# A change to a kernel

A Trainium2 kernel in Tile for eight cores. Each change is traced through the code before it is run; then its result is given, and at the end why.

## The inputs

From the reference program:

~~~python
D_MODEL = 1024
BATCH = 1
SEQ = 2048
DEPTH = 1
SB_HEADS = 8
SB_HEAD_DIM = 64
SB_WIDTH = SB_HEADS * SB_HEAD_DIM
SB_BLOCK = 128
HG_HEADS = 4
HG_HEAD_DIM = 128
HG_WIDTH = HG_HEADS * HG_HEAD_DIM
HG_CHUNK = 64
CONV_WIDTH = 512
CONV_K = 3
N_BRANCH = 3
IN_COLS = 4 * SB_WIDTH + 4 * HG_WIDTH + 4 * CONV_WIDTH + N_BRANCH * D_MODEL
LN_EPS = 1e-5
RMS_EPS = 1e-6
kernel_name = "hybrid_sb_hgrn2_shortconv_deepnorm"
_drawn_inputs = setup_float32
def setup_float32(seed: int = 0) -> dict:
    key = jax.random.key(0)
    ks = jax.random.split(key, 12)
    beta = (8.0 * DEPTH) ** -0.25
    def nrm(k, shape, scale):
        return jax.random.normal(k, shape, jnp.float32) * scale
    return {
        "x": nrm(ks[0], (BATCH, SEQ, D_MODEL), 1.0),
        "c": nrm(ks[1], (BATCH, D_MODEL), 1.0),
        "w_mod": nrm(ks[2], (DEPTH, D_MODEL, 3 * D_MODEL), 0.2 * D_MODEL ** -0.5),
        "b_mod": nrm(ks[3], (DEPTH, 3 * D_MODEL), 0.01),
        "w_in": nrm(ks[4], (DEPTH, D_MODEL, IN_COLS), D_MODEL ** -0.5),
        "conv_w": nrm(ks[5], (DEPTH, CONV_K, CONV_WIDTH), CONV_K ** -0.5),
        "hgrn_norm_w": 1.0 + nrm(ks[6], (DEPTH, HG_HEAD_DIM), 0.02),
        "lower_bounds": nrm(ks[7], (DEPTH, HG_WIDTH), 0.1),
        "w_branch": nrm(ks[8], (DEPTH, N_BRANCH, SB_WIDTH, D_MODEL), beta * SB_WIDTH ** -0.5),
        "w_out": nrm(ks[9], (DEPTH, D_MODEL, D_MODEL), beta * D_MODEL ** -0.5),
        "ln_g": 1.0 + nrm(ks[10], (DEPTH, D_MODEL), 0.02),
        "ln_b": nrm(ks[11], (DEPTH, D_MODEL), 0.02),
    }
def setup_float32(seed=0):
    import zlib
    import numpy as np
    out = dict(_drawn_inputs(seed))
    spreads = {}
    factors = {'b_mod': 8.0, 'hgrn_norm_w': 8.0, 'ln_g': 2.922, 'ln_b': 2.83}
    for name, (base, spread) in spreads.items():
        noise = np.random.default_rng([zlib.crc32(name.encode()), seed]).standard_normal(out[name].shape)
        drawn = base * np.exp(spread * noise) if base else spread * noise
        out[name] = jnp.asarray(drawn.astype(out[name].dtype))
    for name, factor in factors.items():
        out[name] = (out[name] * factor).astype(out[name].dtype)
    return out
def setup_inputs():
    return {k: jnp.asarray(v).astype(jnp.bfloat16) for k, v in setup_float32(0).items()}
~~~

## The kernel

This version passes the check below.

~~~python
import numpy as np
import ml_dtypes
from contextlib import ExitStack
import concourse.bass as bass
from concourse import mybir
from concourse.libnrt import PhysicalAddress, get_dma_mask_from_physical, logical_to_physical_core_id
from concourse.kernels.custom_comms.mesh import tile_mesh_allgather_device, tile_mesh_alltoall_device
BF = mybir.dt.bfloat16
F32 = mybir.dt.float32
U8 = mybir.dt.uint8
ACT = mybir.ActivationFunctionType
ALU = mybir.AluOpType
ALL = ("core_a", "core_b", "hbm")
GROUPS = [list(range(8))]
LN_EPS = 1e-5
RMS_EPS = 1e-6
ALPHA = 2.0 ** 0.25
def input_shard_spec():
    return {"w_mod": (None, None, ALL), "b_mod": (None, ALL)}
def kernel(tc, ins, outs):
    nc = tc.nc
    out = outs[0]
    P = 128
    x, c, w_in = ins["x"], ins["c"], ins["w_in"]
    bf = ml_dtypes.bfloat16
    si = np.arange(P)[:, None]
    ti = np.arange(P)[None, :]
    ident_np = (si == ti).astype(np.float32)
    ntri_np = -(si >= ti).astype(np.float32)
    nones_np = -np.ones((P, P), np.float32)
    mb_np = np.where(si >= ti, -30000.0, 0.0).astype(np.float32)
    ones_np = np.ones((P, P), np.float32)
    cst_np = np.concatenate([ident_np, ntri_np, nones_np, mb_np, ones_np], axis=1).astype(bf)
    cst_d = nc.inline_tensor(cst_np, name="cst_tab")
    msk_d = nc.inline_tensor((si <= ti).astype(np.uint8), name="msk_tab")
    pc_np = np.zeros((8, P, 2), np.float32)
    for r in range(8):
        pc_np[r, :, 0] = r % 2
        pc_np[r, :, 1] = 0.0 if r == 0 else 1.0
    pc_d = nc.inline_tensor(pc_np, name="pc_tab")
    nosync = mybir.DependencyInfo(mybir.DependencyClass.NoSync, mybir.DependencyReason.DATA)
    phase = {"load": nc.scalar.preload_act_table_set("natural_log_exp_and_others"), "since": []}
    def new_phase(set_name):
        ld = nc.scalar.preload_act_table_set(set_name)
        for i in phase["since"]:
            tc.add_manual_dep(ld.ins, i.name, nosync, reason="act table phase")
        phase["load"], phase["since"] = ld, []
    def act(*a, **kw):
        i = nc.scalar.activation(*a, **kw)
        tc.add_manual_dep(i.ins, phase["load"].ins.name, nosync, reason="act table phase")
        phase["since"].append(i.ins)
        return i
    sync = mybir.DependencyInfo(mybir.DependencyClass.Sync, mybir.DependencyReason.DATA)
    es = ExitStack()
    with es:
        per = es.enter_context(tc.sbuf_pool(name="per", bufs=1))
        ps_mm = es.enter_context(tc.psum_pool(name="ps_mm", bufs=3))
        ps_h = es.enter_context(tc.psum_pool(name="ps_h", bufs=1))
        ps_z = es.enter_context(tc.psum_pool(name="ps_z", bufs=4))
        wrk = es.enter_context(tc.sbuf_pool(name="wrk", bufs=3))
        wst = es.enter_context(tc.sbuf_pool(name="wst", bufs=5))
        hgs = ExitStack()
        hg1 = hgs.enter_context(tc.sbuf_pool(name="hg1", bufs=1))
        ears = ExitStack()
        ear = ears.enter_context(tc.sbuf_pool(name="ear", bufs=1))
        xo = per.tile([P, 2, 1024], BF, name="xo")
        wmod = ear.tile([P, 8, 384], BF, name="wmod")
        cst = per.tile([P, 5, P], BF, name="cst")
        prm = per.tile([13, P], BF, name="prm")
        cT = per.tile([P, 8], BF, name="cT")
        bmod = per.tile([1, 384], BF, name="bmod")
        one = per.tile([1, 1], BF, name="one")
        nc.vector.memset(one[:], 1.0)
        nc.sync.dma_start(out=wmod[:], in_=ins["w_mod"][0, :, :].rearrange("(p k) n -> p k n", p=P))
        pid = nc.sync.partition_id()
        nc.scalar.dma_start(out=cT[:], in_=c[0, :].rearrange("(p k) -> p k", p=P))
        nc.scalar.dma_start(out=bmod[:], in_=ins["b_mod"][:, :])
        for h in range(2):
            nc.sync.dma_start(out=xo[:, h, :], in_=x[0, bass.ds(pid * 128 + h * 1024, 128), :])
        nc.sync.dma_start(out=cst[:], in_=cst_d[:, :].rearrange("p (a b) -> p a b", a=5))
        nc.scalar.dma_start(out=prm[0:1, :], in_=ins["hgrn_norm_w"][:, :])
        nc.scalar.dma_start(out=prm[1:13, :], in_=ins["conv_w"][0, :, :].rearrange("k (a p) -> (k a) p", p=P))
        ident, ntri, nones, mb, ones = (cst[:, i, :] for i in range(5))
        def wchunk(src, k, after=None):
            t = wst.tile([P, 4096], BF, name="wst_t")
            v = t[:].rearrange("p (k n) -> p k n", k=k)
            d = nc.sync.dma_start(out=v, in_=src)
            if after is not None:
                tc.add_manual_dep(d.ins, after.ins.name, sync, reason="after the modulation exchange")
            return v
        def wcols(col, after=None):
            return wchunk(w_in[0, :, col:col + 512].rearrange("(k p) n -> p k n", p=P), 8, after)
        wq_t = wst.tile([P, 4096], BF, name="wst_t")
        wq = wq_t[:].rearrange("p (k n) -> p k n", k=8)
        wqs = w_in[0, :, 0:512].rearrange("(k p) n -> p k n", p=P)
        epsl = per.tile([P, 1], F32, name="epsl")
        nc.vector.memset(epsl[:], LN_EPS)
        epsr = per.tile([P, 1], F32, name="epsr")
        nc.vector.memset(epsr[:], RMS_EPS)
        modg = per.tile([P, 8, 3], F32, name="modg")
        qkr = per.tile([P, 8, 256], BF, name="qkr")
        vr = per.tile([P, 8, 128], BF, name="vr")
        shg = hg1.tile([P, 8, 3, 128], BF, name="shg")
        hgr = hg1.tile([P, 8, 384], BF, name="hgr")
        def ln_stats(src, n, after=None):
            st = wrk.tile([P, 2, 6], F32, name="bn_st")
            for j in range(2):
                i = nc.vector.bn_stats(out=st[0:n, j, :], in_=src[:, j * 512:(j + 1) * 512])
                if after is not None:
                    tc.add_manual_dep(i.ins, after.ins.name, nosync, reason="later on the same engine")
            mv = wrk.tile([P, 2], F32, name="bn_mv")
            nc.vector.bn_aggr(out=mv[0:n, :], in_=st[0:n, :, :])
            lv = wrk.tile([P, 1], F32, name="bn_lv")
            act(lv[0:n, :], mv[0:n, 1:2], ACT.Ln, bias=epsl[0:n, :])
            rs = wrk.tile([P, 1], F32, name="bn_rs")
            act(rs[0:n, :], lv[0:n, :], ACT.Exp, scale=-0.5)
            return mv, rs
        xn = ear.tile([P, 2, 1024], BF, name="xn")
        ptr = [ps_mm.tile([P, 4, 2, 128], BF, name="ps_tr", tag="mm") for _ in range(2)]
        cc1 = tc.collective(replica_groups=GROUPS, shared_outs=[modg[:], qkr[:], vr[:]], sems=3,
                            stream="early")
        with cc1 as cc:
            pm = ps_mm.tile([P, 3], F32, name="ps_mod", tag="mm")
            for j in range(3):
                nc.tensor.matmul(pm[:, j:j + 1], lhsT=bmod[:, j * 128:(j + 1) * 128], rhs=one[:], start=True,
                                 stop=False)
                for k in range(8):
                    lastm = nc.tensor.matmul(pm[:, j:j + 1], lhsT=wmod[:, k, j * 128:(j + 1) * 128], rhs=cT[:, k:k + 1],
                                             start=False, stop=(k == 7))
            warm = ps_h.tile([P, 512], F32, name="warm", tag="h")
            warm2 = ps_z.tile([P, 512], F32, name="ps_zt")
            for _ in range(8):
                r_ = _ % 2 * 64
                wm = nc.tensor.matmul((warm2 if r_ else warm)[:], lhsT=cst[r_:r_ + 64, 0, :], rhs=cst[r_:r_ + 64, 0:4, :], start=True, stop=True)
                tc.add_manual_dep(wm.ins, lastm.ins.name, nosync, reason="later on the same engine")
            mymod = per.tile([P, 3], F32, name="mymod")
            mym = nc.scalar.copy(out=mymod[:], in_=pm[:])
            inc = cc.remote_dma_broadcast_einops(modg[:], mymod[:], remote_sem=cc.sems[0], repeat="R p f -> S p R f")
            cc.wait_inc(cc.sems[0], inc, acquire=[modg[:]])
            for n in range(2):
                d = nc.sync.dma_start(out=wq[:, :, n * 256:n * 256 + 256], in_=wqs[:, :, n * 256:n * 256 + 256])
                tc.add_manual_dep(d.ins, mym.ins.name, sync, reason="after the modulation exchange")
            wk = wcols(512, mym)
            wv = wcols(1024, mym)
            whq = wcols(2048, mym)
            mv, rs = ln_stats(xo[:, 0, :], P)
            nc.vector.tensor_scalar(out=xn[:, 0, :], in0=xo[:, 0, :], scalar1=mv[:, 0:1], scalar2=rs[:],
                                    op0=ALU.subtract, op1=ALU.mult)
            for k in range(8):
                nc.tensor.transpose(ptr[k // 4][:, k % 4, 0, :], xn[:, 0, k * 128:(k + 1) * 128], ident)
            nc.tensor.matmul(warm[:], lhsT=ident, rhs=xn[:, 0, 0:512], start=True, stop=True)
            mv, rs = ln_stats(xo[:, 1, :], P)
            nc.vector.tensor_scalar(out=xn[:, 1, :], in0=xo[:, 1, :], scalar1=mv[:, 0:1], scalar2=rs[:],
                                    op0=ALU.subtract, op1=ALU.mult)
            for k in range(8):
                nc.tensor.transpose(ptr[k // 4][:, k % 4, 1, :], xn[:, 1, k * 128:(k + 1) * 128], ident)
            mod = per.tile([P, 24], F32, name="mod")
            nc.vector.tensor_copy(out=mod[:], in_=modg[:].rearrange("p r j -> p (r j)"))
            ops = per.tile([P, 8], F32, name="ops")
            nc.vector.tensor_scalar(out=ops[:], in0=mod[:, 8:16], scalar1=1.0, scalar2=None, op0=ALU.add)
            hc = per.tile([P, 2, 8, 130], BF, name="hc")
            for k in range(8):
                if k < 4:
                    nc.vector.tensor_scalar(out=hc[:, :, k, 2:130], in0=ptr[k // 4][:, k % 4], scalar1=ops[:, k:k + 1],
                                            scalar2=mod[:, k:k + 1], op0=ALU.mult, op1=ALU.add)
                else:
                    nc.scalar.activation(hc[:, :, k, 2:130], ptr[k // 4][:, k % 4], ACT.Identity, bias=mod[:, k:k + 1],
                        scale=ops[:, k:k + 1])
            def pair_mm(w, mp):
                ps = ps_mm.tile([P, 2, 2, 128], F32, name="ps_pr", tag="mm")
                for mi in range(2):
                    j = mp * 2 + mi
                    for k in (0, 4, 1, 2, 5, 3, 6, 7):
                        nc.tensor.matmul(ps[:, mi], lhsT=w[:, k, j * 128:(j + 1) * 128], rhs=hc[:, :, k, 2:130],
                                         start=(k == 0), stop=(k == 7))
                return ps
            def tok_mm(w, h):
                ps = ps_mm.tile([P, 512], F32, name="ps_tk", tag="mm")
                for k in range(8):
                    i = nc.tensor.matmul(ps[:], lhsT=hc[:, h, k, 2:130], rhs=w[:, k, :], start=(k == 0), stop=(k == 7))
                return ps, i
            KT = per.tile([P, 16, 128], BF, name="KT")
            nc.gpsimd.memset(KT[64:128], 0.0)
            vx = per.tile([P, 16, 65], BF, name="vx")
            nc.gpsimd.memset(vx[:, :, 64:65], 1.0)
            sgn = per.tile([P, 4], F32, name="sgn")
            for tb in range(4):
                nc.gpsimd.memset(sgn[:, tb:tb + 1], 2.0 * (tb % 2) - 1.0)
            sqk = ear.tile([P, 8, 256], BF, name="sqk")
            sqkv = sqk[:].rearrange("p (m hp) f -> p m hp f", hp=2)
            for mp in range(2):
                ps = pair_mm(wq, mp)
                for hp in range(2):
                    dst = sqkv[0:64, 2 * mp:2 * mp + 2, hp, :].rearrange("p m (h t) -> p m h t", h=2)
                    if hp == 0:
                        nc.vector.tensor_copy(out=dst, in_=ps[0:64])
                    else:
                        nc.scalar.activation(dst, ps[64:128], ACT.Copy)
            for mp in range(2):
                ps = pair_mm(wk, mp)
                for hp in range(2):
                    dst = sqkv[64:128, 2 * mp:2 * mp + 2, hp, :].rearrange("p m (h t) -> p m h t", h=2)
                    if hp == 0:
                        nc.vector.tensor_scalar(out=dst, in0=ps[0:64], scalar1=0.125, scalar2=None, op0=ALU.mult)
                    else:
                        lastk = nc.scalar.activation(dst, ps[64:128], ACT.Copy, scale=0.125)
            whf = wcols(2048 + 512, lastk)
            inc = cc.remote_dma_broadcast_einops(qkr[:], sqk[:], remote_sem=cc.sems[1],
                                                 rearrange="R P S F -> S P R F")
            cc.wait_inc(cc.sems[1], inc, acquire=[qkr[:]])
            sv = ear.tile([P, 8, 2, 64], BF, name="sv")
            for h in range(2):
                ps, lastt = tok_mm(wv, h)
                lastv = (nc.vector.tensor_copy if h == 0 else nc.scalar.copy)(
                    out=sv[:, :, h, :], in_=ps[:].rearrange("p (r f) -> p r f", r=8))
                if h == 0:
                    sv0 = lastv
            inc = cc.remote_dma_broadcast_einops(vr[:], sv[:].rearrange("p r h f -> p r (h f)"),
                                                 remote_sem=cc.sems[2], rearrange="R P S F -> S P R F")
            cc.wait_inc(cc.sems[2], inc, acquire=[vr[:]])
            whi = wcols(2048 + 1024, lastv)
        for h in range(2):
            nc.vector.tensor_copy(out=KT[0:64, h * 8:h * 8 + 8, :], in_=qkr[64:128, :, h * 128:(h + 1) * 128])
        for h in range(2):
            nc.gpsimd.tensor_copy(out=vx[:, h * 8:h * 8 + 8, 0:64], in_=vr[:, :, h * 64:(h + 1) * 64])
        xh = ear.tile([4, 1024], BF, name="xh")
        nc.sync.dma_start(out=xh[0:2, :], in_=x[0, bass.ds((pid * 128 + 2046) % 2048, 2), :])
        nc.sync.dma_start(out=xh[2:4, :], in_=x[0, bass.ds(pid * 128 + 1022, 2), :])
        pc = per.tile([P, 2], F32, name="pc")
        nc.sync.dma_start(out=pc[:], in_=pc_d[bass.ds(pid, 1), :, :].rearrange("o p b -> p (o b)"))
        msk = per.tile([P, P], U8, name="msk")
        nc.sync.dma_start(out=msk[:], in_=msk_d[:, :])
        pp = ps_h.tile([P, 13], BF, name="ps_t", tag="h")
        i = nc.tensor.transpose(pp[:], prm[:], ident[0:13, 0:13])
        tc.add_manual_dep(i.ins, lastt.ins.name, nosync, reason="later on the same engine")
        prmT = per.tile([P, 13], F32, name="prmT")
        i = nc.vector.tensor_copy(out=prmT[:], in_=pp[:])
        tc.add_manual_dep(i.ins, sv0.ins.name, nosync, reason="later on the same engine")
        xhn = ear.tile([4, 1024], BF, name="xhn")
        mv, rs = ln_stats(xh[:], 4, after=sv0)
        nc.vector.tensor_scalar(out=xhn[:], in0=xh[:], scalar1=mv[0:4, 0:1], scalar2=rs[0:4, :],
                                op0=ALU.subtract, op1=ALU.mult)
        pth = ps_h.tile([P, 8, 4], BF, name="ps_trh", tag="h")
        for k in range(8):
            nc.tensor.transpose(pth[:, k, :], xhn[:, k * 128:(k + 1) * 128], ident[0:4, 0:4])
        for h in range(2):
            hh = wrk.tile([P, 8, 2], F32, name="hh")
            nc.vector.tensor_mul(out=hh[:], in0=pth[:, :, 2 * h:2 * h + 2],
                                 in1=ops[:].unsqueeze(2).to_broadcast([P, 8, 2]))
            nc.vector.tensor_add(out=hc[:, h, :, 0:2], in0=hh[:],
                                 in1=mod[:, 0:8].unsqueeze(2).to_broadcast([P, 8, 2]))
        ears.close()
        hge = hgs.enter_context(tc.sbuf_pool(name="hge", bufs=1, reuse_waits="tile"))
        lng = per.tile([P, 1024], BF, name="lng")
        lnb = per.tile([P, 1024], BF, name="lnb")
        G = per.tile([P, 1024], BF, name="G")
        sza = per.tile([P, 4, 2, 128], BF, name="sza")
        szb = per.tile([P, 4, 2, 128], BF, name="szb")
        ycT = per.tile([P, 4, 2, 128], BF, name="ycT")
        gts = per.tile([P, 24, 2, 128], BF, name="gts")
        pu = per.tile([P, 4, 2, 130], BF, name="pu")
        late, st = {"wb": {}}, {}
        zcr = per.tile([P, 4, 2, 128], BF, name="zcr")
        accT = per.tile([P, 2, 8, 128], BF, name="accT")
        def halo_mm(w, j):
            ps = ps_mm.tile([P, 2, 130], F32, name="ps_halo", tag="mm")
            for k in range(8):
                nc.tensor.matmul(ps[:], lhsT=w[:, k, j * 128:(j + 1) * 128], rhs=hc[:, :, k, :],
                                 start=(k == 0), stop=(k == 7))
            return ps
        def sigmoid(src, dst):
            t = wrk.tile([P, 2, 2, 128], F32, name="sg_t", bufs=2)
            act(t[:], src, ACT.Exp, scale=-1.0)
            act(t[:], t[:], ACT.Ln, bias=1.0)
            act(dst, t[:], ACT.Exp, scale=-1.0)
        def hg_inputs():
            for mp in range(2):
                ps = pair_mm(whq, mp)
                src = ps[:].rearrange("p m h t -> p (m h) t")
                sgq = wrk.tile([P, 2, 2, 128], BF, name="sg")
                sigmoid(ps[:], sgq[:])
                nc.vector.tensor_mul(out=shg[:, 4 * mp:4 * mp + 4, 0, :], in0=src,
                                     in1=sgq[:].rearrange("p m h t -> p (m h) t"))
                yield 2.1
            for mp in range(2):
                ps = pair_mm(whf, mp)
                src = ps[:].rearrange("p m h t -> p (m h) t")
                nc.vector.tensor_copy(out=shg[:, 4 * mp:4 * mp + 4, 1, :], in_=src)
                yield 2.1
            shgv = shg[:].rearrange("p (m h) s f -> p m h s f", h=2)
            for h in range(2):
                ps, _ = tok_mm(whi, h)
                nc.vector.tensor_copy(out=shgv[:, :, h, 2, :], in_=ps[:].rearrange("p (m f) -> p m f", m=4))
                yield 2.1
            tile_mesh_alltoall_device(tc, hgr[:], shg[:].rearrange("p r s f -> p r (s f)"), replica_groups=GROUPS,
                                      stream="hg")
            st["hg_in"] = True
            tail_consts()
            yield 0.5
        def filler():
            for col, dst in ((1536, sza), (3584, szb)):
                w = wcols(col)
                for mp in range(2):
                    nc.vector.tensor_copy(out=dst[:, 2 * mp:2 * mp + 2], in_=pair_mm(w, mp)[:])
                    yield 2.1
            wpre, wu = wcols(4096), wcols(4096 + 1024)
            for j in range(4):
                a = halo_mm(wpre, j)
                pre = wrk.tile([P, 2, 130], F32, name="pre", bufs=2)
                nc.scalar.copy(out=pre[:], in_=a[:])
                b_ = halo_mm(wu, j)
                nc.vector.tensor_mul(out=pu[:, j], in0=b_[:], in1=pre[:])
                yield 2.2
            nc.vector.tensor_scalar(out=pu[:, :, 0, 0:2], in0=pu[:, :, 0, 0:2], scalar1=pc[:, 1:2], scalar2=None,
                                    op0=ALU.mult)
            wpost, wz = wcols(4096 + 512), wcols(4096 + 1536)
            for mp in range(2):
                cv = wrk.tile([P, 2, 2, 128], F32, name="cv", bufs=2)
                for ji in range(2):
                    j = mp * 2 + ji
                    nc.vector.tensor_scalar(out=cv[:, ji], in0=pu[:, j, :, 2:130],
                                            scalar1=prmT[:, 1 + 8 + j:1 + 9 + j], scalar2=None, op0=ALU.mult)
                    for kk in (1, 0):
                        nc.vector.scalar_tensor_tensor(out=cv[:, ji], in0=pu[:, j, :, kk:kk + 128],
                                                       scalar=prmT[:, 1 + 4 * kk + j:2 + 4 * kk + j], in1=cv[:, ji],
                                                       op0=ALU.mult, op1=ALU.add)
                a = pair_mm(wpost, mp)
                nc.vector.tensor_mul(out=cv[:], in0=a[:], in1=cv[:])
                yield 2.1
                a = pair_mm(wz, mp)
                nc.scalar.copy(out=zcr[:, 2 * mp:2 * mp + 2], in_=a[:])
                nc.vector.tensor_mul(out=ycT[:, 2 * mp:2 * mp + 2], in0=a[:], in1=cv[:])
                yield 2.1
            for ch in (4, 5, 2, 3):
                w = wcols(6144 + ch * 512)
                for mp in range(2):
                    ps = pair_mm(w, mp)
                    m_ = ch * 4 + mp * 2
                    ev = nc.vector.tensor_copy(out=gts[:, m_:m_ + 2], in_=ps[:])
                    yield 2.1
                if ch == 2:
                    late["wo"] = []
                    for n in range(2):
                        wo = per.tile([P, 8, 512], BF, name=f"wo{n}")
                        d = nc.sync.dma_start(out=wo[:], in_=ins["w_out"][0, :, n * 512:(n + 1) * 512].rearrange("(k p) n -> p k n", p=P))
                        tc.add_manual_dep(d.ins, st.get("sin", ev).ins.name, sync, reason="not ahead of the exchanges")
                        late["wo"].append(wo[:])
                    scale_wo()
            late["wga"] = [wcols(6144 + ch * 512) for ch in range(2)]
            for br in (2, 1, 0):
                late["wb"][br] = wchunk(ins["w_branch"][0, br].rearrange("(k p) n -> p k n", p=P), 4)
            while not st.get("hg_done"):
                yield 2
            lat = st["lat"] = es.enter_context(tc.sbuf_pool(name="lat", bufs=1, reuse_waits="tile"))
            st["ogt"] = []
            for hf in range(2):
                ogt = [lat.tile([P, 7, 512 >> hf], BF, name=f"ogt{hf}_{j}") for j in range(2 << hf)]
                for o in ogt:
                    nc.gpsimd.memset(o[:], 0.0)
                st["ogt"].append(ogt)
            sigmoids()
            for ch in range(2):
                for mp in range(2):
                    nc.vector.tensor_copy(out=gts[:, 4 * ch + 2 * mp:4 * ch + 2 * mp + 2], in_=pair_mm(late["wga"][ch], mp)[:])
            act(gts[:, 0:8], gts[:, 0:8], ACT.Sigmoid)
            new_phase("natural_log_exp_and_others")
            for hf in range(2):
                for _ in branch(2, hf):
                    pass
            yield 12.6
            pace[0] = 2.0
            st["last"] = True
            hgrn_gated()
            yield from branch(1, 0)
        def sigmoids():
            new_phase("sigmoid_and_others")
            S4 = [P, 4, 2, 128]
            sg = wrk.tile(S4, BF, name="sgl", bufs=2)
            act(sg[:], zcr[:], ACT.Sigmoid)
            nc.vector.tensor_mul(out=ycT[:], in0=ycT[:], in1=sg[:])
            act(gts[:, 16:24], gts[:, 16:24], ACT.Sigmoid)
            sg = wrk.tile(S4, BF, name="sgl", bufs=2)
            act(sg[:], szb[:], ACT.Sigmoid)
            nc.vector.tensor_scalar(out=szb[:], in0=szb[:], scalar1=prmT[:, 0:1], scalar2=None, op0=ALU.mult)
            nc.vector.tensor_mul(out=szb[:], in0=szb[:], in1=sg[:])
            act(gts[:, 8:16], gts[:, 8:16], ACT.Sigmoid)
            sg = wrk.tile(S4, BF, name="sgl", bufs=2)
            act(sg[:], sza[:], ACT.Sigmoid)
            nc.vector.tensor_mul(out=sza[:], in0=sza[:], in1=sg[:])
        ybr = per.tile([P, 8, 128], BF, name="ybr")
        def hgrn():
            h4 = hgr[:].rearrange("p r (s t) -> p r s t", s=3)
            qr, fr, vh = h4[:, :, 0, :], h4[:, :, 1, :], h4[:, :, 2, :]
            F3 = [P, 8, 128]
            ef = hge.tile(F3, F32, name="ef")
            act(ef[:], fr, ACT.Exp, scale=-1.0)
            nc.vector.tensor_scalar(out=ef[:], in0=ef[:], scalar1=1e18, scalar2=None, op0=ALU.min)
            lg = hge.tile(F3, F32, name="lg")
            act(lg[:], ef[:], ACT.Ln, bias=1.0)
            yield 0
            rstm = hge.tile(F3, BF, name="rstm")
            nc.gpsimd.memset(rstm[:], 1.0)
            nc.gpsimd.memset(rstm[:, :, 0:1], 0.0)
            b3 = hge.tile(F3, F32, name="b")
            nc.vector.tensor_tensor_scan(out=b3[:].rearrange("p c t -> p (c t)"),
                                         data0=rstm[:].rearrange("p c t -> p (c t)"),
                                         data1=lg[:].rearrange("p c t -> p (c t)"),
                                         initial=0.0, op0=ALU.mult, op1=ALU.add)
            b4 = b3[:].rearrange("p c (j t) -> p (c j) t", t=32)
            mids = b4[:, :, 15:16]
            yield 0
            act(ef[:], lg[:], ACT.Exp, scale=-1.0)
            kT = hge.tile(F3, BF, name="kT")
            nc.vector.tensor_scalar(out=kT[:], in0=ef[:], scalar1=-1.0, scalar2=1.0, op0=ALU.mult, op1=ALU.add)
            yield 0
            dt_ = lg
            d4 = dt_[:].rearrange("p c (j t) -> p (c j) t", t=32)
            nc.vector.tensor_tensor(out=d4, in0=mids.to_broadcast([P, 32, 32]), in1=b4, op=ALU.subtract)
            dq = ef
            nc.vector.tensor_scalar(out=dq[:], in0=dt_[:], scalar1=80.0, scalar2=None, op0=ALU.min)
            nc.vector.tensor_scalar(out=dt_[:], in0=dt_[:], scalar1=-80.0, scalar2=None, op0=ALU.max)
            qd = hge.tile(F3, BF, name="qd")
            act(qd[:], dq[:], ACT.Exp)
            nc.vector.tensor_mul(out=qd[:], in0=qd[:], in1=qr)
            yield 0
            kdd = hge.tile(F3, BF, name="kdd")
            act(kdd[:], dt_[:], ACT.Exp, scale=-1.0)
            nc.vector.tensor_mul(out=kdd[:], in0=kdd[:], in1=kT[:])
            yield 0
            m3 = b3[:].rearrange("p c (j t) -> p c j t", t=32)[:, :, :, 15]
            fx = hge.tile([P, 8, 6, 4], F32, name="fx")
            nc.gpsimd.memset(fx[:], 0.0)
            for i in range(1, 4):
                nc.vector.tensor_tensor(out=fx[:, :, i, 0:i], in0=m3[:, :, 0:i],
                                        in1=m3[:, :, i:i + 1].to_broadcast([P, 8, i]), op=ALU.subtract)
            nc.vector.tensor_tensor(out=fx[:, :, 4, :], in0=m3, in1=b3[:, :, 127:128].to_broadcast([P, 8, 4]),
                                    op=ALU.subtract)
            nc.vector.tensor_scalar(out=fx[:, :, 5, :], in0=m3, scalar1=-1.0, scalar2=None, op0=ALU.mult)
            fe = hge.tile([P, 8, 6, 4], BF, name="fe")
            act(fe[:], fx[:], ACT.Exp)
            dend = hge.tile([P, 8], F32, name="dend")
            act(dend[:], b3[:, :, 127], ACT.Exp, scale=-1.0)
            def scaled(out, src, i, n):
                nc.gpsimd.tensor_tensor(
                    out=out[:, :, 0:32 * n].rearrange("p c (j t) -> p c j t", t=32),
                    in0=src[:, :, 0:32 * n].rearrange("p c (j t) -> p c j t", t=32),
                    in1=fe[:, :, i, 0:n].unsqueeze(3).to_broadcast([P, 8, n, 32]), op=ALU.mult)
            ke = hge.tile(F3, BF, name="ke")
            scaled(ke, kdd, 4, 4)
            yield 0
            cumd = hge.tile([P, 8], F32, name="cumd")
            nc.vector.memset(cumd[:, 0:1], 1.0)
            zz = hge.tile([P, 8], F32, name="zz")
            nc.vector.memset(zz[:], 0.0)
            nc.vector.tensor_tensor_scan(out=cumd[:, 1:8], data0=dend[:, 0:7], data1=zz[:, 0:7], initial=1.0,
                                         op0=ALU.mult, op1=ALU.add)
            pt = ps_h.tile(F3, BF, name="ps_tr", tag="h")
            for cc_ in range(8):
                nc.tensor.transpose(pt[:, cc_, :], ke[:, cc_, :], ident)
            keT = hge.tile(F3, BF, name="keT")
            nc.vector.tensor_copy(out=keT[:], in_=pt[:])
            yield 1
            S = hge.tile([P, 9, 128], F32, name="S")
            nc.vector.memset(S[:, 0, :], 0.0)
            for q4 in range(2):
                ps = ps_h.tile([P, 4, 128], F32, name="ps_kv", tag="h")
                for b_ in range(4):
                    cc_ = q4 * 4 + b_
                    nc.tensor.matmul(ps[:, b_, :], lhsT=keT[:, cc_, :], rhs=vh[:, cc_, :], start=True, stop=True)
                for b_ in range(4):
                    cc_ = q4 * 4 + b_
                    nc.vector.scalar_tensor_tensor(out=S[:, cc_ + 1, :], in0=S[:, cc_, :], scalar=dend[:, cc_:cc_ + 1],
                                                   in1=ps[:, b_, :], op0=ALU.mult, op1=ALU.add)
                yield 1
            send = hge.tile([P, 128], BF, name="send")
            nc.vector.tensor_copy(out=send[:], in_=S[:, 8, :])
            sg_ = hge.tile(F3, BF, name="sgat")
            tile_mesh_allgather_device(tc, sg_[:], send[:], "R p f -> S p R f", replica_groups=GROUPS, stream="state")
            sin = hge.tile([P, 128], BF, name="sin")
            nc.scalar.dma_start(out=sin[:], in_=sg_[:, bass.ds((nc.scalar.partition_id() // 2) * 2, 1), :].rearrange("p o f -> p (o f)"))
            kd = []
            for i in range(3):
                kk = hge.tile(F3, BF, name=f"kd{i}")
                nc.gpsimd.memset(kk[:, :, 32 * (i + 1):128], 0.0)
                scaled(kk, kdd, i, i + 1)
                kd.append(kk)
            kk = ke
            scaled(kk, kdd, 3, 4)
            kd.append(kk)
            qc = hge.tile(F3, BF, name="qc")
            scaled(qc, qd, 5, 4)
            yield 0
            att = kT
            nc.gpsimd.memset(att[:], 0.0)
            for q4 in range(2):
                ps = ps_h.tile([P, 4, 128], F32, name="ps_sc", tag="h")
                for b_ in range(4):
                    cc_ = q4 * 4 + b_
                    for i in range(4):
                        nc.tensor.matmul(ps[:, b_, 32 * i:32 * i + 32], lhsT=kd[i][:, cc_, :],
                                         rhs=qd[:, cc_, 32 * i:32 * i + 32], start=True, stop=True)
                nc.vector.copy_predicated(att[:, q4 * 4:q4 * 4 + 4, :],
                                          msk[:].unsqueeze(1).to_broadcast([P, 4, 128]), ps[:])
                yield 1
            st["sin"] = nc.vector.tensor_scalar(out=sin[:], in0=sin[:], scalar1=pc[:, 0:1], scalar2=None, op0=ALU.mult)
            St = keT
            for cc_ in range(8):
                nc.vector.scalar_tensor_tensor(out=St[:, cc_, :], in0=sin[:], scalar=cumd[:, cc_:cc_ + 1],
                                               in1=S[:, cc_, :], op0=ALU.mult, op1=ALU.add)
            yield 0
            ysb = rstm
            ss = hge.tile([P, 8], F32, name="ss")
            for q4 in range(2):
                po = ps_h.tile([P, 4, 128], F32, name="ps_ho", tag="h")
                for b_ in range(4):
                    cc_ = q4 * 4 + b_
                    nc.tensor.matmul(po[:, b_, :], lhsT=att[:, cc_, :], rhs=vh[:, cc_, :], start=True, stop=False)
                    nc.tensor.matmul(po[:, b_, :], lhsT=qc[:, cc_, :], rhs=St[:, cc_, :], start=False, stop=True)
                for b_ in range(4):
                    cc_ = q4 * 4 + b_
                    junk = wrk.tile([P, 128], BF, name="junk")
                    act(junk[:], po[:, b_, :], ACT.Square, accum_out=ss[:, cc_:cc_ + 1])
                lv = wrk.tile([P, 4], F32, name="rlv")
                act(lv[:], ss[:, q4 * 4:q4 * 4 + 4], ACT.Ln, scale=1.0 / 128, bias=epsr[:])
                rr = wrk.tile([P, 4], F32, name="rrs")
                act(rr[:], lv[:], ACT.Exp, scale=-0.5)
                nc.vector.tensor_mul(out=ysb[:, q4 * 4:q4 * 4 + 4, :], in0=po[:],
                                     in1=rr[:].unsqueeze(2).to_broadcast([P, 4, 128]))
                yield 1
            tile_mesh_alltoall_device(tc, ybr[:], ysb[:], replica_groups=GROUPS, stream="yb")
        q3 = qkr[:].rearrange("p r (h t) -> p r h t", h=2)
        def att_scores(t):
            g, bi, sb = t["g"], t["bi"], t["sb"]
            d = sb - 4 * g
            c0 = max(0, d) * 128
            z = ps_z.tile([P, 512], F32, name="ps_zt")
            r0 = (g % 2) * 4 + max(0, d)
            nc.tensor.matmul(z[:, c0:], lhsT=KT[:, sb, :], rhs=q3[:, r0:(g % 2) * 4 + 4, g // 2, :],
                             start=True, stop=False, skip_group_check=True)
            if d >= 0:
                nc.tensor.matmul(z[:, c0:c0 + 128], lhsT=ident, rhs=mb, start=False, stop=False,
                                 skip_group_check=True)
            nc.vector.tensor_scalar(out=z[:, c0:], in0=z[:, c0:], scalar1=40.0, scalar2=None, op0=ALU.min)
            e = wrk.tile([P, 512], F32, name="e")
            act(e[:, c0:], z[:, c0:], ACT.Exp)
            sp = wrk.tile([P, 512], BF, name="sp", bufs=4)
            act(sp[:, c0:], e[:, c0:], ACT.Ln, bias=1.0)
            t["z"], t["sp"] = z, sp
        run = {}
        def att_values(t):
            g, bi, sb, z, sp = t["g"], t["bi"], t["sb"], t["z"], t["sp"]
            d = sb - 4 * g
            c0 = max(0, d) * 128
            if bi == 0:
                run["acc"] = wrk.tile([P, 4, 64], F32, name="acc", bufs=1)
                nc.gpsimd.memset(run["acc"][:], 0.0)
                run["w"] = wrk.tile([P, 4], F32, name="stick", bufs=2)
                nc.gpsimd.tensor_copy(out=run["w"][:], in_=sgn[:])
            po = z[:, 0:260].rearrange("p (b f) -> p b f", f=65)
            nc.tensor.matmul(z[:, c0:], lhsT=ntri, rhs=sp[:, c0:], start=False, stop=True,
                             skip_group_check=True)
            a = wrk.tile([P, 512], BF, name="a")
            act(a[:, c0:], z[:, c0:], ACT.Exp)
            for tb in range(max(0, d), 4):
                nc.tensor.matmul(po[:, tb, :], lhsT=a[:, tb * 128:(tb + 1) * 128], rhs=vx[:, sb, :], start=True,
                                 stop=True, skip_group_check=True)
            acc, w = run["acc"], run["w"]
            t0 = max(0, d)
            pv = wrk.tile([P, 4, 64], F32, name="pv", bufs=2)
            nc.vector.tensor_mul(out=pv[:, t0:], in0=po[:, t0:, 0:64],
                                 in1=w[:, t0:].unsqueeze(2).to_broadcast([P, 4 - t0, 64]))
            if sb > 0:
                nc.vector.tensor_sub(out=acc[:, t0:], in0=pv[:, t0:], in1=acc[:, t0:])
                nc.vector.scalar_tensor_tensor(out=w[:, t0:], in0=po[:, t0:, 64], scalar=1.0, in1=w[:, t0:],
                                               op0=ALU.subtract, op1=ALU.mult)
            else:
                nc.vector.tensor_sub(out=yas[g // 2][:, (g % 2) * 4:(g % 2) * 4 + 4, :], in0=acc[:], in1=pv[:])
        yar = {}
        def tail_consts():
            og = per.tile([P, 8], F32, name="og1")
            i = nc.vector.tensor_scalar(out=og[:], in0=mod[:, 16:24], scalar1=1.0, scalar2=None, op0=ALU.add)
            tc.add_manual_dep(i.ins, sv0.ins.name, nosync, reason="later on the same engine")
            for q4 in range(2):
                pg = ps_h.tile([P, 4, 128], F32, name="ps_g", tag="h")
                for b_ in range(4):
                    k = q4 * 4 + b_
                    dg = wrk.tile([P, P], BF, name="dg")
                    nc.vector.tensor_scalar(out=dg[:], in0=ident, scalar1=og[:, k:k + 1], scalar2=None, op0=ALU.mult)
                    nc.tensor.matmul(pg[:, b_, :], lhsT=ones, rhs=dg[:], start=True, stop=True)
                nc.vector.tensor_copy(out=G[:, q4 * 512:(q4 + 1) * 512], in_=pg[:].rearrange("p a b -> p (a b)"))
        def scale_wo():
            for n in range(2):
                for k in range(8):
                    wo = late["wo"][n][:, k:k + 1, :]
                    nc.gpsimd.tensor_tensor(out=wo, in0=wo,
                                            in1=G[:, n * 512:(n + 1) * 512].unsqueeze(1).to_broadcast([P, 1, 512]),
                                            op=ALU.mult)
        def hgrn_gated():
            st["ybT"] = []
            for hf in range(2):
                t = st["lat"].tile([P, 4, 128], BF, name="ybT", bufs=2)
                pt = ps_h.tile([P, 4, 128], BF, name="ps_ty", tag="h")
                for kt in range(4):
                    nc.tensor.transpose(pt[:, kt, :], ybr[:, 2 * kt + hf, :], ident)
                nc.vector.tensor_mul(out=t[:], in0=pt[:], in1=szb[:, :, hf, :])
                st["ybT"].append(t[:])
        def branch(br, hf):
            rhs = st["ybT"][hf] if br == 1 else ycT[:, :, hf, :]
            wb = late["wb"][br]
            for q4 in range(2):
                ps = ps_mm.tile([P, 4, 128], F32, name="ps_bc", tag="mm")
                for b_ in range(4):
                    m_ = q4 * 4 + b_
                    for kt in range(4):
                        nc.tensor.matmul(ps[:, b_], lhsT=wb[:, kt, m_ * 128:(m_ + 1) * 128], rhs=rhs[:, kt],
                                         start=(kt == 0), stop=(kt == 3))
                gsl = gts[:, br * 8 + q4 * 4:br * 8 + q4 * 4 + 4, hf, :]
                asl = accT[:, hf, q4 * 4:q4 * 4 + 4]
                if br == 2:
                    nc.vector.tensor_mul(out=asl, in0=ps[:], in1=gsl)
                else:
                    t_ = wrk.tile([P, 4, 128], BF, name="mt")
                    nc.vector.tensor_mul(out=t_[:], in0=ps[:], in1=gsl)
                    (nc.gpsimd if hf else nc.vector).tensor_tensor(out=asl, in0=asl, in1=t_[:], op=ALU.add)
                yield 1.1
        def to_root(cc, j, n, dst, src):
            for arm in tc.SwitchCoreId([mybir.EngineType.Pool]):
                rank = arm.logical % 8
                phys = [logical_to_physical_core_id(arm.logical - rank + r, arm.node_id_4, trn_type="TRN2")
                        for r in range(8)]
                masks = [get_dma_mask_from_physical(p_, phys[0]) for p_ in phys]
                if rank == 0:
                    if j == 0:
                        cc.wait_entry_barrier(synchronizes=[dst])
                    cc.wait_inc(cc.sems[j], sum(bin(m).count("1") for m in masks[1:]), acquire=[dst])
                else:
                    root = PhysicalAddress.from_phys(phys[0], node_id=arm.node_id_4)
                    cc.remote_dma(dst[:, rank - 1, :], src, remote_sem=cc.sems[j], pid=root.pnc,
                                  routing_id=root.rid, dma_engine_mask=masks[rank], local_sem=cc.sems[n])
                    if j == n - 1:
                        cc.wait_inc(cc.sems[n], n * bin(masks[rank]).count("1"), acquire_for_writing=[src],
                                    block_collective=True)
        def tail_branch(hf):
            lat, wb = st["lat"], late["wb"]
            yaT = lat.tile([P, 4, 128], BF, name="yaT", bufs=2)
            yav = yar[hf][:].rearrange("p (a b) f -> p a (b f)", b=2)
            pt = ps_h.tile([P, 4, 128], BF, name="ps_ty", tag="h")
            for kt in range(4):
                nc.tensor.transpose(pt[:, kt, :], yav[:, kt, :], ident)
            st["yaT"] = nc.vector.tensor_mul(out=yaT[:], in0=pt[:], in1=sza[:, :, hf, :])
            mT = lat.tile([P, 8, 128], BF, name="mT", bufs=2)
            for q4 in range(2):
                ps = ps_mm.tile([P, 4, 128], F32, name="ps_br", tag="mm")
                for b_ in range(4):
                    m_ = q4 * 4 + b_
                    for kt in range(4):
                        nc.tensor.matmul(ps[:, b_, :], lhsT=wb[0][:, kt, m_ * 128:(m_ + 1) * 128], rhs=yaT[:, kt, :],
                                         start=(kt == 0), stop=(kt == 3))
                t_ = wrk.tile([P, 4, 128], BF, name="mt")
                nc.vector.tensor_mul(out=t_[:], in0=ps[:], in1=gts[:, q4 * 4:q4 * 4 + 4, hf, :])
                nc.vector.tensor_add(out=mT[:, q4 * 4:q4 * 4 + 4, :], in0=accT[:, hf, q4 * 4:q4 * 4 + 4], in1=t_[:])
                yield 1.6
            st["mT", hf] = mT
        def tail_project(hf):
            lat, wo, mT = st["lat"], late["wo"], st["mT", hf]
            r = lat.tile([P, 1024], F32, name="r", bufs=2)
            for n in range(2):
                ps = ps_mm.tile([P, 512], F32, name="ps_y", tag="mm")
                for k in range(8):
                    nc.tensor.matmul(ps[:], lhsT=mT[:, k, :], rhs=wo[n][:, k, :], start=(k == 0), stop=(k == 7))
                nc.vector.scalar_tensor_tensor(out=r[:, n * 512:(n + 1) * 512], in0=xo[:, hf, n * 512:(n + 1) * 512],
                                               scalar=ALPHA, in1=ps[:], op0=ALU.mult, op1=ALU.add)
                yield 1.6
            mv, rs = ln_stats(r[:], P)
            st["ln", hf] = r, mv, rs
        def tail_norm(hf):
            r, mv, rs = st["ln", hf]
            fo = st["lat"].tile([P, 1024], BF, name="fo", bufs=2)
            orows = out[0, hf * 1024:(hf + 1) * 1024, :].rearrange("(r p) d -> p r d", p=P)
            nmr = wrk.tile([P, 1], F32, name="bn_nm")
            def normalize(c0, c1):
                act(fo[:, c0:c1], r[:, c0:c1], ACT.Identity, bias=nmr[:], scale=rs[:])
            def affine(c0, c1):
                i = nc.vector.tensor_mul(out=fo[:, c0:c1], in0=fo[:, c0:c1], in1=lng[:, c0:c1])
                nc.vector.tensor_add(out=fo[:, c0:c1], in0=fo[:, c0:c1], in1=lnb[:, c0:c1])
                return i
            def deliver(cc, j, c0, c1):
                nc.scalar.dma_start(out=orows[:, 0, c0:c1], in_=fo[:, c0:c1])
                to_root(cc, j, len(ogt), ogt[j][:], fo[:, c0:c1])
                nc.sync.dma_start(out=orows[:, 1:8, c0:c1], in_=ogt[j][:])
            def bias_nmr():
                nc.vector.scalar_tensor_tensor(out=nmr[:], in0=mv[:, 0:1], scalar=-1.0, in1=rs[:], op0=ALU.mult,
                                               op1=ALU.mult)
            ogt = st["ogt"][hf]
            group = dict(replica_groups=GROUPS, shared_outs=[o[:] for o in ogt], stream=f"out{hf}")
            if hf == 0:
                bias_nmr()
                for c0 in (0, 512):
                    normalize(c0, c0 + 512)
                for c0 in (0, 512):
                    tc.add_manual_dep(affine(c0, c0 + 512).ins, st["yaT"].ins.name, nosync,
                                      reason="later on the same engine")
                yield
                with tc.collective(sems=3, **group) as cc:
                    for j in range(2):
                        deliver(cc, j, 512 * j, 512 * j + 512)
                return
            for c0 in (0, 256):
                nc.vector.scalar_tensor_tensor(out=r[:, c0:c0 + 256], in0=r[:, c0:c0 + 256], scalar=mv[:, 0:1],
                                               in1=lng[:, c0:c0 + 256], op0=ALU.subtract, op1=ALU.mult)
            bias_nmr()
            normalize(512, 1024)
            with tc.collective(sems=5, **group) as cc:
                for j in range(4):
                    c0 = j * 256
                    if j < 2:
                        nc.vector.scalar_tensor_tensor(out=fo[:, c0:c0 + 256], in0=r[:, c0:c0 + 256], scalar=rs[:],
                                                       in1=lnb[:, c0:c0 + 256], op0=ALU.mult, op1=ALU.add)
                    else:
                        affine(c0, c0 + 256)
                    deliver(cc, j, c0, c0 + 256)
        def side():
            yield from hg_inputs()
            for t, src in ((lng, ins["ln_g"]), (lnb, ins["ln_b"])):
                nc.sync.dma_start(out=t[:], in_=src[:, :].to_broadcast([P, 1024]))
            yield from filler()
            while 0 not in yar:
                yield 2
            yield from tail_branch(0)
            yield from tail_project(0)
            yield from branch(1, 1)
        hgg, sd = hgrn(), side()
        credit, pace = [0.0], [1.95]
        def pump():
            if st.get("hg_in") and not st.get("hg_done"):
                with tc.high_priority(offset=400):
                    if next(hgg, "end") == "end":
                        hgs.close()
                        st["hg_done"] = True
            credit[0] += pace[0]
            while credit[0] > 0.0:
                credit[0] -= next(sd, 1.0)
        tiles = [{"g": g, "bi": bi, "sb": 4 * g + 3 - bi} for g in (1, 0, 3, 2) for bi in range(4 * g + 4)]
        yas = [per.tile([P, 8, 64], BF, name=f"yas{hf}") for hf in range(2)]
        SKEW = 2
        for i in range(len(tiles) + SKEW):
            with tc.high_priority(offset=200 if st.get("last") else 0):
                if i < len(tiles):
                    att_scores(tiles[i])
                if i >= SKEW:
                    t = tiles[i - SKEW]
                    att_values(t)
            if i >= SKEW:
                if t["sb"] == 0:
                    g = t["g"]
                    hf = g // 2
                    if g % 2 == 0:
                        yr = per.tile([P, 8, 64], BF, name=f"yar{hf}")
                        tile_mesh_alltoall_device(tc, yr[:], yas[hf][:], replica_groups=GROUPS, stream=f"ya{hf}")
                        yar[hf] = yr
                pump()
        for _ in sd:
            pass
        for _ in tail_branch(1):
            pass
        norm0 = tail_norm(0)
        next(norm0)
        for _ in tail_project(1):
            pass
        for gen in (norm0, tail_norm(1)):
            for _ in gen:
                pass
~~~

## The check

Each version is built for the chip and then run in the instruction-level simulator with its race detector on. The run must end, and the outputs must be finite and agree with the reference within bounds. A version can fail by a data race, a semaphore race, a deadlock, NaN or inf, wrong values, a read of memory that it has not written, or a refusal by the build. The simulator fills memory that was never written with NaN and refuses most reads of bytes that still belong to an earlier tile. Tile gives a tile its slot at its first write; tiles of one tag take their slots in the order in which the code first writes them, while other ready work may be reordered; a deadlock over slots is found when the kernel is built.

## Change 1, to the kernel above

~~~diff
--- before.py
+++ after.py
@@ -301,7 +301,7 @@
             for col, dst in ((1536, sza), (3584, szb)):
                 w = wcols(col)
                 for mp in range(2):
-                    nc.vector.tensor_copy(out=dst[:, 2 * mp:2 * mp + 2], in_=pair_mm(w, mp)[:])
+                    nc.scalar.copy(out=dst[:, 2 * mp:2 * mp + 2], in_=pair_mm(w, mp)[:])
                     yield 2.1
             wpre, wu = wcols(4096), wcols(4096 + 1024)
             for j in range(4):
@@ -318,10 +318,10 @@
                 cv = wrk.tile([P, 2, 2, 128], F32, name="cv", bufs=2)
                 for ji in range(2):
                     j = mp * 2 + ji
-                    nc.vector.tensor_scalar(out=cv[:, ji], in0=pu[:, j, :, 2:130],
+                    nc.gpsimd.tensor_scalar(out=cv[:, ji], in0=pu[:, j, :, 2:130],
                                             scalar1=prmT[:, 1 + 8 + j:1 + 9 + j], scalar2=None, op0=ALU.mult)
                     for kk in (1, 0):
-                        nc.vector.scalar_tensor_tensor(out=cv[:, ji], in0=pu[:, j, :, kk:kk + 128],
+                        nc.gpsimd.scalar_tensor_tensor(out=cv[:, ji], in0=pu[:, j, :, kk:kk + 128],
                                                        scalar=prmT[:, 1 + 4 * kk + j:2 + 4 * kk + j], in1=cv[:, ji],
                                                        op0=ALU.mult, op1=ALU.add)
                 a = pair_mm(wpost, mp)
@@ -336,7 +336,7 @@
                 for mp in range(2):
                     ps = pair_mm(w, mp)
                     m_ = ch * 4 + mp * 2
-                    ev = nc.vector.tensor_copy(out=gts[:, m_:m_ + 2], in_=ps[:])
+                    ev = nc.scalar.copy(out=gts[:, m_:m_ + 2], in_=ps[:])
                     yield 2.1
                 if ch == 2:
                     late["wo"] = []
@@ -570,7 +570,7 @@
             nc.vector.tensor_mul(out=pv[:, t0:], in0=po[:, t0:, 0:64],
                                  in1=w[:, t0:].unsqueeze(2).to_broadcast([P, 4 - t0, 64]))
             if sb > 0:
-                nc.vector.tensor_sub(out=acc[:, t0:], in0=pv[:, t0:], in1=acc[:, t0:])
+                nc.gpsimd.tensor_sub(out=acc[:, t0:], in0=pv[:, t0:], in1=acc[:, t0:])
                 nc.vector.scalar_tensor_tensor(out=w[:, t0:], in0=po[:, t0:, 64], scalar=1.0, in1=w[:, t0:],
                                                op0=ALU.subtract, op1=ALU.mult)
             else:
~~~

### Trace

1. The diff, hunk by hunk.
 - Hunk 1: the copy of `pair_mm(w, mp)` into `sza`/`szb` moves from VectorE to ScalarE; PSUM tag "mm" read, `[P,2,2,128]` F32 to BF.
 - Hunk 2: the three convolution operations per `j` move to GpSimd: one `tensor_scalar` and two `scalar_tensor_tensor`, on `cv` (F32), `pu` (BF), `prmT` (F32 `[P,1]` scalar).
 - Hunk 3: the gate copy into `gts` moves to ScalarE; `ev` is now a ScalarE instruction.
 - Hunk 4: `acc = pv - acc` in `att_values` moves to GpSimd; `pv` and `acc` are `wrk` tiles, F32.

2. Hunk 1, operands. `nc.scalar.copy(out=zcr[...], in_=a[:])` already has the same source shape and a BF SBUF destination. ScalarE reads PSUM and writes SBUF. Bytes: `dst[:, 0:2]` then `dst[:, 2:4]`, both halves of four written. The first later readers are `act(sg[:], szb[:], ACT.Sigmoid)` and the `sza` one, through tracked tiles.

3. Does a plain ScalarE copy upset the activation tables? It does not go through `act`, so no manual edge ties it to `phase["load"]`. The Trainium skill (ScalarE: Activation LUTs) says copy sits in every set as filler. `zcr` and `pre` copies run the same way between `Exp`/`Ln` phases. The set in force therefore does not matter.

4. Hunk 2, memory. Does GpSimd touch PSUM? `pu = per.tile(...)`, `cv = wrk.tile(...)`, `prmT = per.tile([P, 13], F32...)`: all SBUF. The PSUM read `nc.vector.tensor_mul(out=cv[:], in0=a[:], in1=cv[:])` stays on VectorE. The PSUM bar in the Trainium skill's PSUM page is not met.

5. Hunk 2, is the operation legal on GpSimd? `tensor_scalar` and `scalar_tensor_tensor` are elementwise with a pointer scalar. The kernel's GpSimd uses so far are `memset`, `tensor_copy`, `tensor_tensor`. The Trainium skill does not list `scalar_tensor_tensor` for GpSimd, nor exclude it. Shapes: `cv[:, ji]` is `[P,2,128]`, `pu[:, j, :, kk:kk+128]` is `[P,2,128]` with row step 130. For `kk=1`, columns 1..128; `kk=0`, 0..127; `tensor_scalar` 2..129; all inside 130. Scalars: j=0 gives `prmT[:,9:10]`, `[:,5:6]`, `[:,1:2]`; j=3 gives 12, 8, 4; within 13. All start at partition 0. Whether the builder offers the method on this engine stays a residual risk.

6. Hunk 2, ordering. Writers of `pu` are VectorE `tensor_mul` per j and the halo `tensor_scalar`; now the reader is another engine, and Tile tracks RAW per tile. Successive GpSimd operations on `cv[:, ji]` are in place, same partitions, so each Q7 core reads its own 16 partitions. The Trainium skill (GPSIMD reference) warns only when a different core wrote them. Tile adds semaphores regardless. `cv` has bufs=2 and two trips, so the slot is never reused there.

7. Hunk 3. `ev` reaches `tc.add_manual_dep(d.ins, st.get("sin", ev).ins.name, sync, ...)`. Does `nc.scalar.copy` return an object with `.ins`? `mym = nc.scalar.copy(...)` is used as `mym.ins.name`, which closes that. Order of `ch` is 4, 5, 2, 3; at `ch == 2`, `ev` comes from mp=1. The DMA then waits on a ScalarE copy issued earlier, whose producers (`pair_mm`, `hc`, `w`) are earlier too. Destinations: ch=4 m_ 16, 18; ch=3 m_ 12, 14; inside 24.

8. Can the ScalarE queue now cycle with the "mm" slots (bufs=3)? For its data a copy waits only for its matmuls, and the matmuls wait for a slot freed by earlier readers. In the convolution, PSUM `a` from `wpost` waits on VectorE, which waits on `cv` from GpSimd, which waits on `pu`, all traced earlier. GpSimd could be held by collective waits such as `to_root`'s Pool arms, but those come at the tail; the exchanges issued earlier depend on data sent by the peers' own earlier work, and no peer's send depends on `cv`. All eight cores run the same program, and no backward edge appears.

9. PSUM banks: ScalarE copy against TensorE write. Each "mm" tile is padded to its own bank, and Tile orders a reuse after the reader's release.

10. Hunk 4. `acc` is set by `nc.gpsimd.memset`; GpSimd then subtracts: `out=acc`, `in0=pv`, `in1=acc`, SBUF F32, same shape `[P,4-t0,64]`. First trip g=1, sb=7: d=3, t0=3, so `acc[:,3:]`; middle sb=4: t0=0; last sb=0 takes the VectorE branch, reading `acc` and `pv`. Is the in-place `acc` aliased dangerously? Same index, elementwise. `pv` bufs=2 is released after the GpSimd read. `acc` bufs=1: the next group's memset waits for the `yas` subtraction, earlier in the order. `tensor_sub` exists as a helper on VectorE; GpSimd performs `TENSOR_TENSOR` and `tensor_tensor` is used there already. Values: fp32 either way.

11. Numeric change: same rounding to BF for copies, fp32 arithmetic elsewhere. No space changes.

12. Weighing. No race, cycle or value fault follows. The riskiest access is GpSimd `scalar_tensor_tensor` on `cv`; `pu`, `prmT` and `cv` all being SBUF tiles closes the memory rule. What remains is a possible builder refusal of that operation on this engine. The forecast is a pass.

Verdict before the run: it passes the check (chance of passing: 77 in 100).

### Result

The version was refused by the build.

~~~text
ValueError: I-1123: Engine Pool is invalid for TensorScalarPtr instruction. Must be DVE. A scalar_tensor_tensor runs only on the Vector engine (DVE), and the compiler refuses the program. Use nc.vector.scalar_tensor_tensor
~~~

## Trying a fix

Steps 5 and 12 of the trace left this open: whether the builder takes `scalar_tensor_tensor` on GpSimd. The message says it does not: a TensorScalarPtr instruction on Engine Pool must be DVE. The only such call is hunk 2's tap accumulation over `for kk in (1, 0)`, so that one line returns to `nc.vector`.

~~~diff
--- before.py
+++ after.py
@@ -322,5 +322,5 @@
                                             scalar1=prmT[:, 1 + 8 + j:1 + 9 + j], scalar2=None, op0=ALU.mult)
                     for kk in (1, 0):
-                        nc.gpsimd.scalar_tensor_tensor(out=cv[:, ji], in0=pu[:, j, :, kk:kk + 128],
+                        nc.vector.scalar_tensor_tensor(out=cv[:, ji], in0=pu[:, j, :, kk:kk + 128],
                                                        scalar=prmT[:, 1 + 4 * kk + j:2 + 4 * kk + j], in1=cv[:, ji],
                                                        op0=ALU.mult, op1=ALU.add)
~~~

No `scalar_tensor_tensor` on GpSimd is left. The first tap stays there as `tensor_scalar`, and Tile orders the VectorE taps after it through `cv`. No tile, slot or byte count changes. The remaining risk is that the build also refuses `tensor_scalar` with a pointer scalar, or `tensor_sub`, on GpSimd. Both are simple elementwise forms, and the message names only `scalar_tensor_tensor`, so a pass is likely. Chance of passing: 87 in 100.

The patched version passed the check.

The run confirms that the build takes the pointer-scalar `tensor_scalar` and the `tensor_sub` on GpSimd; the patched version was not run on a chip. The patch cures the fault: the refused operation is gone from Pool. It gives up two of the three convolution operations per `j`, eight instructions in all, and moves the handover of `cv` from GpSimd to VectorE ahead of the taps. The ScalarE copies, the `tensor_scalar` and the `tensor_sub` stay moved.

## Why change 1 failed

The rule that decides the case comes from the build's message: a `scalar_tensor_tensor` runs on VectorE alone, wherever its operands lie. Before the change every call of it was written on `nc.vector`, which protected these lines. The bar does not reach the neighbouring `tensor_scalar`, although that one also takes its scalar from `prmT`: the patched version keeps it on GpSimd and passes.

The trace in hindsight. Step 5 stood at the right line and asked the right question, "is the operation legal on GpSimd?". It then turned to shapes and left the builder's answer as a residual risk. Step 12 ranked that same operation as the riskiest, yet said the SBUF tiles close "the memory rule", which is a different rule from the engine rule in doubt. The verdict then gave 77 for a pass.

The printed kernel held a clue, not a proof: all its `scalar_tensor_tensor` calls are on `nc.vector`, while its GpSimd compute is `memset`, `tensor_copy` and `tensor_tensor`, as step 5 itself listed. An operation new to its engine, with nothing to support it, deserved a much lower chance. The clue is not a rule either: `tensor_scalar` was just as new to GpSimd and was accepted.

Step 10's subtraction on GpSimd holds: the patched version keeps it. Step 6's case of three GpSimd operations in place on `cv` was not run; the patched version ran with one on GpSimd and two on VectorE, and no race was reported.

Step 7 is wrong that the `w_out` DMA waits on the ScalarE copy: `ev` is only the default of `st.get("sin", ev)`. By the yields and `pace`, `hgrn()` sets `st["sin"]` in the 20th call of `pump()`, and `filler()` reaches that DMA in the 27th, so the edge goes to the VectorE `tensor_scalar` on `sin`. Step 8's "no peer's send depends on `cv`" holds for the earlier exchanges only: the `fo` that `to_root` sends depends on `cv` through `ycT`, `accT` and `mT`. Neither slip bears on the refusal.

To carry over. When a change moves an instruction to another engine, check that the engine may run that operation before its operands and ordering; a `scalar_tensor_tensor` moved to GpSimd is refused by the build even with every operand in SBUF.
